# A change to a kernel

A Trainium2 kernel in raw Bass. Each change is traced through the code before it is run; then its result is given, and at the end why.

## The inputs

From the reference program:

~~~python
D_MODEL = 1024
BATCH = 1
SEQ = 256
DEPTH = 2
GRID_W = 64
CTX_LEN = 256
EPS = 1e-6
F_FLOOR = 1e-20
N_MOD = 6
HG_WIDTH = 512
HG_HEADS = 4
HG_DIM = HG_WIDTH // HG_HEADS
CHUNK = 16
SC_WIDTH = 512
SC_HALF = SC_WIDTH // 2
CONV_W = 3
IN_COLS = 5 * HG_WIDTH + 3 * SC_WIDTH
SPLITS = tuple(HG_WIDTH * i for i in range(1, 6)) + (5 * HG_WIDTH + SC_WIDTH, 5 * HG_WIDTH + 2 * SC_WIDTH)
PEER_HEADS = 8
PEER_QDIM = 256
PEER_HALF = PEER_QDIM // 2
N_KEYS = 128
N_EXPERTS = N_KEYS * N_KEYS
PEER_TOPK = 16
PEER_BLOCK = 128
N_MIXERS = 3
N_LAYERS_A = (DEPTH + 2) // N_MIXERS
N_LAYERS_B = (DEPTH + 1) // N_MIXERS
N_LAYERS_C = DEPTH // N_MIXERS
HEAD_DIM = 64
N_HEADS = D_MODEL // (2 * HEAD_DIM)
V_HEAD_DIM = 2 * HEAD_DIM
Q_BLOCK = 128
ROPE_THETA = 10000.0
D_FF = 4 * D_MODEL
HYENA_EMB_DIM = 33
HYENA_FILTER_ORDER = 64
HYENA_SHORT_WIDTH = 3
HYENA_DECAY_TARGET = 1e-2
HYENA_FAST_DECAY_PCT = 0.3
HYENA_SLOW_DECAY_PCT = 1.5
CONV_WIDTH = 31
NORM_EPS = 1e-6
LN_EPS = 1e-5
def setup_inputs(seed=0):
    out = dict(first_inputs(seed))
    for name, value in second_inputs(seed + 1).items():
        if name != "x":
            out[name + "_2"] = value
    return out
def setup_inputs(seed=0):
    import zlib
    import numpy as np
    out = dict(_drawn_inputs(seed))
    spreads = {}
    factors = {'ctx': 15.378,
     'c_ctx': 6.63,
     'norm_mlp_post_2': 2.872,
     'attn_lambda_2': 8.0,
     'attn_subln_2': 21.499,
     'hy_b_in_2': 4.31,
     'hy_b_short_2': 5.367,
     'hy_filt_freq_2': 3.697,
     'hy_b_out_2': 64.0,
     'norm_mix_pre_2': 2.779,
     'norm_mix_post_2': 2.839}
    for name, (base, spread) in spreads.items():
        noise = np.random.default_rng([zlib.crc32(name.encode()), seed]).standard_normal(out[name].shape)
        drawn = base * np.exp(spread * noise) if base else spread * noise
        out[name] = jnp.asarray(drawn.astype(out[name].dtype))
    for name, factor in factors.items():
        out[name] = (out[name] * factor).astype(out[name].dtype)
    return out
~~~

## The kernel

This version passes the check below. Parts that the changes do not touch are left out, as marked.

~~~python
from contextlib import ExitStack
import numpy as np
import concourse.bass as bass
from concourse import mybir
from concourse.alu_op_type import AluOpType as ALU
ACT = mybir.ActivationFunctionType
AX = mybir.AxisListType.X
F32 = mybir.dt.float32
F32R = mybir.dt.float32r
U32 = mybir.dt.uint32
U8 = mybir.dt.uint8
P = 128
T = 256
NT = T // P
D = 1024
# ... lines 16 to 18 left out
HEADS = 4
# ... lines 20 to 30 left out
EMB, ORDER = 33, 64
# ... lines 32 to 34 left out
TWO_PI = 2.0 * np.pi
ROUND = 1.5 * 2.0 ** 23
class Steps:
    def __init__(self, eng, sem):
        self.eng, self.sem, self.n = eng, sem, 0
    def do(self, ins):
        self.n += 1
        ins.then_inc(self.sem, 1)
    def settle(self):
        self.eng.wait_ge(self.sem, self.n)
class Linear:
    def __init__(self, src, n, g0, e0, gens, split, m0, count):
        self.src, self.n, self.g0, self.e0, self.gens = src, n, g0, e0, gens
        self.split, self.m0 = split, m0
        self.count = count
def program(nc, A, out):
# ... lines 51 to 57 left out
    def sem(name):
        return ctx.enter_context(nc.semaphore(name))
    with ctx:
        ring = sb("ring", [P, 2, KT, CW])
        xs = sb("xs", [P, NT, D])
        cs = sb("cs", [P, NT, D])
# ... lines 64 to 66 left out
        GAIN, SCALE, SHIFT = range(3)
        GATE = SCALE
        pgate = sb("pgate", [P, D])
# ... lines 70 to 74 left out
        states = sb("states", [P, 2, HEADS, P])
# ... lines 76 to 81 left out
        ARENA = 27776
        arena = sb("arena", [P, ARENA])
        W_HI = 2 * (FF // P) * T + NT * D
        hT_hi, hT_lo = rounded("hT_hi", [P, KT, T], "hT"), rounded("hT_lo", [P, KT, T], "hB")
        w_lo = rounded("w_lo", [P, 2, KT, CW], "ring")
        w_hi = rounded("w_hi", [P, 2, KT, CW], "arena", W_HI)
# ... lines 88 to 93 stand in the diff
                self.at = 0
            def take(self, *dims):
                n = int(np.prod(dims))
                flat = arena[:, self.at:self.at + n]
                self.at += n
                assert self.at <= ARENA, self.at
                if len(dims) == 1:
                    return flat
                names = "abcd"[:len(dims)]
                return flat.rearrange(f"p ({' '.join(names)}) -> p {' '.join(names)}",
                                      **{k: v for k, v in zip(names, dims)})
# ... lines 105 to 112 left out
        ring_done = sem("ring_done")
# ... lines 114 to 134 left out
        st_out = sem("st_out")
# ... lines 136 to 154 left out
        tab_in = sem("tab_in")
# ... lines 156 to 170 left out
        f_mm = sem("f_mm")
        f_arg = sem("f_arg")
        f_lin = sem("f_lin")
        f_red = sem("f_red")
# ... lines 175 to 180 stand in the diff
        vv_ready = sem("vv_ready")
        y_freq = sem("y_freq")
        conv_mm = sem("conv_mm")
# ... lines 184 to 191 left out
        def linear(src, n, gens=None, split=False):
# ... lines 193 to 282 left out
        MAIN = 13 * 1024
# ... lines 284 to 312 left out
        a.at = MAIN
# ... lines 314 to 336 left out
        assert a.at <= W_HI
        a.at = W_HI
        prob = a.take(2, 2, 2 * T)
        aT = a.take(2, 4, P)
        oN = a.take(NT, D)
        yA = oN
        a = Area()
        a.at = 2 * (FF // P) * T
        hid_sq = cs
        yM = cs
        a = Area()
        zT = a.take(24, T)
# ... lines 349 to 375 stand in the diff
            (convc[:, :, :, :], A["convT"]), (condS[:, :, :], A["condT"]),
            (cs[:, :, :], A["ctx"].rearrange("(t p) d -> p t d", p=P)),
# ... lines 378 to 380 left out
        att_tabs = [
            (cosT, A["rope_cos"].rearrange("(t p) d -> p t d", p=P)),
            (sinT.rearrange("p t c x f -> p t (c x f)"), A["rope_sin"].rearrange("(t p) d -> p t d", p=P)),
            (subln, A["attn_subln"].partition_broadcast(P)),
# ... lines 385 to 396 stand in the diff
        block = ctx.enter_context(nc.Block())
        def run(*stages):
# ... lines 399 to 401 left out
        RATE = (6, 5), (1, 1), (6, 5)
        def blend(parts, others):
            n = 0
            for part in parts:
                for _ in part:
                    yield
                    n += 1
                    if n % 3 == 0 and next(others, others) is not others:
                        yield
            for _ in others:
                yield
        def weave(p, rate, segment, segments, *stages):
            pieces = (x for stage in stages for x in stage)
            more, g, due = True, 0, 0
            while g <= ALLGRP:
                plain = NGRP - g % NGRP if g % NGRP >= 2 else 0
                if more or plain < 2:
                    segment(p, g)
                    g += 1
                    due += rate[0]
                    while more and due >= rate[1]:
                        due -= rate[1]
                        more = next(pieces, pieces) is not pieces
                else:
                    n = plain // 2 * 2
                    segments(p, g, n)
                    g += n
            run(pieces)
        def wall_at(eng, n):
            eng.drain().then_inc(wall, 1)
            eng.wait_ge(wall, 4 * (n + 1))
        @block.sync
        def _(sp):
            def chunk(L, c, i, u):
                g = L.g0 + u
                sp.wait_ge(ring_done, i * 2 + (g + 1))
                if L.split:
                    for q in range(QUARTERS):
                        ks = slice(q * KT // QUARTERS, (q + 1) * KT // QUARTERS)
                        sp.dma_start(ring[:, g % 2, ks, :], L.src(c)[:, ks, :]).then_inc(part_full[g % 2][q], 16)
                else:
                    sp.dma_start(ring[:, g % 2], L.src(c)).then_inc(ring_full[g % 2], 16)
# ... lines 444 to 451 left out
            def load_rows(name):
                if stage_no[name]:
                    sp.wait_ge(vec_used, stage_no[name])
                for row, src in rows[name]:
                    sp.dma_start(vec[:, row, :], src.partition_broadcast(P)).then_inc(vec_full, 16)
            def modulation(l):
                L = L_mod[l]
                with sp.Fori(0, L.n // 2) as i:
                    for u in range(2):
                        chunk(L, i * 2 + u, i, u)
                        sp.wait_ge(mod_stored[u], i * 16 + 16 * (6 * l + 1))
                        sp.dma_start(mod_io[0:2, u, :], A["b_mod4"][l, bass.ds(i * (2 * CW) + u * CW, CW)].partition_broadcast(2)
                                     ).then_inc(bias_in[u], 16)
            def modulated(l):
                for s in range(2):
                    sp.wait_ge(mod_stored[s], 16 * (6 * (l + 1) + 1))
            def peer_weights(name, p):
                load_rows(name)
                sp.dma_start(subk, A["subkT"][p // 2]).then_inc(subk_in, 16)
                weights(L_wq[p])
            modulation(0)
            modulated(0)
            for j, name in enumerate(("c0", "x0")):
# ... lines 475 to 479 left out
                modulation(j + 1)
            modulated(1)
# ... lines 482 to 487 stand in the diff
            weights(L_out[3])
            peer_weights("p_x1", 2)
            modulation(3)
# ... lines 491 to 511 left out
        def _(pe):
# ... lines 513 to 595 left out
            def modulation(l):
                L = L_mod[l]
                with pe.Fori(0, L.n // 2) as i:
                    for u in range(2):
                        s, e = enter(L, u, i, L.e0 + u), L.e0 + u
                        o = ps[0:2, 2 * (e % 2), :]
                        for k in range(KT):
                            mm = pe.matmul(o, condS[:, k, 2 * (l // 2):2 * (l // 2) + 2], ring[:, s, k, :],
                                           start=k == 0, stop=k == KT - 1)
                        mm.then_inc(ring_done, 1)
            def mixer(m):
                L = L_in[m]
                n = {0: 0, 1: 1, 3: 2}.get(m)
                def part(c, lo, hi):
# ... lines 610 to 659 left out
                if m != 2:
                    for h in range(HEADS):
# ... lines 662 to 665 left out
                        if m != 0:
                            if h == 0:
                                pe.wait_ge(st_out, 1 if m == 1 else 2)
# ... lines 669 to 734 left out
            def mlp(i):
                turn_norm(f"n_m{i}")
                features(L_up[i], hT)
                L = L_down[i]
                for c in range(8):
                    e = L.e0 + c // 4
# ... lines 741 to 746 stand in the diff
                turn_norm("n_" + name)
                mixer(j)
                turn_norm("p_" + name)
                peer(j)
# ... lines 751 to 756 stand in the diff
            peer(2)
            modulation(3)
# ... lines 759 to 761 left out
            wall_at(pe, 0)
# ... lines 763 to 770 left out
            tokens(L_ao, hT)
            wall_at(pe, 1)
# ... lines 773 to 806 stand in the diff
            pe.wait_ge(vv_ready, 1)
            for t in range(NT):
                for half in range(2):
                    for j in range(4):
                        mm = pe.transpose(ps[:, 4 + 2 * t + half, j * P:(j + 1) * P],
# ... lines 812 to 820 stand in the diff
                    for ft in range(NT):
                        mm = pe.matmul(o, Yf[:, part, ft, b * P:(b + 1) * P], idft[:, part, ft, :],
                                       start=part == 0 and ft == 0, stop=part == 1 and ft == NT - 1)
# ... lines 824 to 832 stand in the diff
            roots = [0]
            def root(col):
                roots[0] += 1
                act.wait_ge(ms_ready, roots[0])
                act.activation(stat[:, col:col + NT], stat[:, col:col + NT], ACT.Sqrt, bias=eps[:, 0:1]).then_inc(root_ready, 1)
# ... lines 838 to 849 left out
            def copy_features(L, c, dst, func=ACT.Copy):
                chunk_there(L, c)
                act.activation(dst.rearrange("p b t -> p (b t)"), pair(L.e0 + c), func).then_inc(bank_free, 1)
            def copy_tokens(L, c, dst):
                chunk_there(L, c)
                e = L.e0 + c
                act.activation(dst, ps[:, 2 * (e % 2):2 * (e % 2) + 2, :], ACT.Copy).then_inc(bank_free, 1)
            def split_high(L, c):
                s = (L.g0 + c) % 2
                for q in range(QUARTERS):
                    ks = slice(q * KT // QUARTERS, (q + 1) * KT // QUARTERS)
                    act.wait_ge(part_full[s][q], 16 * L.count[c])
                    act.activation(w_hi[:, s, ks, :], ring[:, s, ks, :], ACT.Copy).then_inc(high_done, 1)
            def turn(name, dst):
                r = turn_no[name]
                for q in range(4):
                    t, half = q // 2, q % 2
                    act.wait_ge(tr_done, 4 * r + q + 1)
                    act.activation(dst[:, 4 * half:4 * half + 4, t * P:(t + 1) * P],
                                   ps[:, 4 + q, :].rearrange("p (j t) -> p j t", j=4), ACT.Copy).then_inc(tr_out, 1)
# ... lines 870 to 879 left out
            def norm_pieces(name):
                root(0)
                yield
                turn_parts(name)
                yield
            def modulation(l):
                L = L_mod[l]
                for c in range(L.n):
                    s = c % 2
                    act.wait_ge(bank_free, L.e0 + c + 3)
                    act.dma_start(mods[l, :, c * CW:(c + 1) * CW], mod_io[0:2, s, :]).then_inc(mod_stored[s], 16)
                    yield
            def mixer(m):
                L = L_in[m]
                for c, s, k in ((0, SF, KF), (1, SB, KB)):
                    chunk_there(L, c)
                    act.activation(s.rearrange("p h t -> p (h t)"), pair(L.e0 + c), ACT.Sigmoid)
                    act.activation(k.rearrange("p h t -> p (h t)"), pair(L.e0 + c), ACT.Sigmoid,
                                   scale=-1.0).then_inc(bank_free, 1)
# ... lines 899 to 903 left out
                else:
# ... lines 905 to 923 left out
                    act.activation(ORS.rearrange("p h t -> p (h t)"), ps[:, 6:8, :].rearrange("p a b -> p (a b)"),
                                   ACT.Sqrt, bias=eps[:, 0:1]).then_inc(o_root, 1)
                    yield
                if m in (0, 2):
                    k = m // 2
                    act.wait_ge(kr_turned, k + 1)
                    act.activation(KRN.rearrange("p d s h k -> p (d s) (h k)"), ps[:, 4:8, :], ACT.Copy).then_inc(kr_out, 1)
                    yield
                    act.wait_ge(st_done, k + 1)
                    act.activation(states[:, :, :, :].rearrange("p d h v -> p d (h v)"), ps[:, 4:6, :],
                                   ACT.Copy).then_inc(st_out, 1)
# ... lines 935 to 943 left out
            def peer_part(p, n):
                t, q = n // PARTS, n % PARTS
                if q == 0:
# ... lines 947 to 949 left out
                    act.activation(sc.rearrange("p j k -> p (j k)"), ps[:, 4:8, :].rearrange("p a b -> p (a b)"),
                                   ACT.Copy).then_inc(score_out, 1)
# ... lines 952 to 959 left out
            def peer_parts(p):
                return [peer_part(p, n) for n in range(1, NT * PARTS)]
# ... lines 962 to 965 left out
            def segment(p, g):
                if g < ALLGRP:
                    gelu(ALLGRP * p, g)
            def segments(p, g, n):
# ... lines 970 to 972 left out
            def kv_pieces():
                for c, dst in enumerate((kcN[:, :, 0:CW], kcN[:, :, CW:D], vN[:, 0:NT, 0:CW], vN[:, 0:NT, CW:D])):
                    copy_tokens(L_kv, c, dst)
# ... lines 976 to 981 stand in the diff
                    act.wait_ge(s_bias, j + 1)
                    if j >= 2:
                        act.wait_ge(a_turned, j - 1)
                    for half in range(2):
                        act.activation(prob[:, par, half, :], ps[:, b + half, :], ACT.Exp, scale=AD ** -0.5,
                                       bias=a_small[:, par, half:half + 1],
# ... lines 988 to 992 left out
                act.activation(ao_ms, ao_ms, ACT.Sqrt, scale=1.0 / P, bias=eps[:, 0:1]).then_inc(ao_root, 1)
            def attention_out(j):
# ... lines 995 to 998 left out
                act.activation(aT[:, par].rearrange("p a b -> p (a b)"), ps[:, par, :], ACT.Copy).then_inc(a_out, 1)
# ... lines 1000 to 1002 left out
            def mlp(i):
                stream = [(L, c) for L in (L_up[i], L_down[i]) for c in range(8)]
                turn_norm(f"n_m{i}")
                L = L_up[i]
                for c in range(8):
                    n = 8 * i + c
                    sq = hid_sq[:, c % 2, :]
                    chunk_there(L, c)
                    if c >= 2:
                        act.wait_ge(hid, n - 1)
                    act.activation(sq, pair(L.e0 + c), ACT.Relu).then_inc(bank_free, 1)
                    act.wait_ge(bank_free, L.e0 + c + 3)
                    act.activation(sq, sq, ACT.Square).then_inc(sq_done, 1)
                    act.wait_ge(sq_done, n + 1)
                    act.activation(hid_hi[:, 4 * c:4 * c + 4, :].rearrange("p b t -> p (b t)"), sq, ACT.Copy).then_inc(hid_high, 1)
                    split_high(*stream[c + 2])
                L = L_down[i]
                for c in range(2, 8):
                    split_high(L, c)
                    if c in (5, 7):
                        b = 0 if c == 5 else 1
                        act.wait_ge(ring_done, L.g0 + 4 * b + 3 + 3)
                        e = L.e0 + b
                        act.activation(yM[:, :, b * CW:(b + 1) * CW], ps[:, 2 * (e % 2):2 * (e % 2) + 2, :],
                                       ACT.Copy).then_inc(bank_free, 1)
                root(2)
            act.wait_ge(lam_sums, 1)
            act.activation(lb[:, :, :, :], lb[:, :, :, :], ACT.Exp).then_inc(lam_exps, 1)
            run(modulation(0))
# ... lines 1032 to 1038 stand in the diff
            wall_at(act, 0)
            turn_norm("n_q")
            for c, dst in enumerate((qN[:, :, 0:CW], qN[:, :, CW:D], kxN[:, :, 0:CW], kxN[:, :, CW:D],
                                     vN[:, NT:, 0:CW], vN[:, NT:, CW:D])):
                copy_tokens(L_qkv, c, dst)
# ... lines 1044 to 1051 left out
                copy_tokens(L_ao, c, yA[:, :, c * CW:(c + 1) * CW])
            root(2)
            wall_at(act, 1)
# ... lines 1055 to 1074 stand in the diff
                e = L_hin.e0 + c
                for b in range(4):
                    j = 4 * c + b
                    ins = act.activation(zT[:, j, :], ps[:, 2 * (e % 2) + b // 2, (b % 2) * T:(b % 2 + 1) * T],
                                         ACT.Identity, bias=hyb[:, j:j + 1])
                ins.then_inc(bank_free, 1)
                after(L_hin, c)
            r = turn_no["vv"]
            for q in range(4):
                act.wait_ge(tr_done, 4 * r + q + 1)
# ... lines 1085 to 1093 stand in the diff
            roots = [0]
            dve.sem_inc(axpy_done, 2 * GROUP)
            dve.sem_inc(dot_done, GROUP)
# ... lines 1097 to 1100 left out
            st.do(dve.tensor_tensor(lb[:, 0], lb[:, 0], oml[:, 0], ALU.subtract))
            dve.tensor_tensor(lb[:, 1], lb[:, 1], oml[:, 0], ALU.subtract).then_inc(lam_sums, 1)
            dve.wait_ge(lam_exps, 1)
            st.do(dve.tensor_tensor(oml[:, 0], lb[:, 0], lb[:, 1], ALU.add))
# ... lines 1105 to 1117 left out
            def rms(src, col, junk):
                for t in range(NT):
                    ins = dve.tensor_tensor_reduce(junk[:, t, :], src[:, t, :], src[:, t, :], 1.0 / D, 0.0, ALU.mult,
                                                   ALU.add, stat[:, col + t:col + t + 1])
                ins.then_inc(ms_ready, 1)
# ... lines 1123 to 1126 left out
            def split_low(L, c):
                s = (L.g0 + c) % 2
                for q in range(QUARTERS):
                    ks = slice(q * KT // QUARTERS, (q + 1) * KT // QUARTERS)
                    dve.wait_ge(high_done, QUARTERS * (L.m0 + c) + q + 1)
                    dve.tensor_tensor(w_lo[:, s, ks, :], ring[:, s, ks, :], w_hi[:, s, ks, :].bitcast(F32),
                                      ALU.subtract).then_inc(low_done, 1)
            def turn_low(name):
                for q in range(4):
                    to = (slice(None), slice(4 * (q % 2), 4 * (q % 2) + 4), slice(q // 2 * P, (q // 2 + 1) * P))
                    dve.wait_ge(tr_out, 4 * turn_no[name] + q + 1)
                    dve.tensor_tensor(hT_lo[to], ps[:, 4 + q, :].rearrange("p (j t) -> p j t", j=4), hT_hi[to].bitcast(F32),
                                      ALU.subtract).then_inc(tr_low, 1)
# ... lines 1140 to 1147 left out
            def norm(name, src):
# ... lines 1149 to 1157 left out
                for t in range(NT):
                    dve.tensor_tensor(hN[:, t, :], hN[:, t, :], vec[:, SHIFT, :], ALU.add).then_inc(normed, 1)
# ... lines 1160 to 1162 left out
            def norm_pieces(name, src):
                norm(name, src)
                yield
                yield
            def gated(name, L, dst, tmp):
# ... lines 1168 to 1178 left out
                for t in range(NT):
                    ins = dve.tensor_tensor(dst[:, t, :], dst[:, t, :], tmp[:, t, :], ALU.add)
                    if t < NT - 1:
                        st.do(ins)
                ins.then_inc(resid, 1)
# ... lines 1184 to 1186 left out
            def post(name, y):
# ... lines 1188 to 1195 left out
                for t in range(NT):
                    ins = dve.tensor_tensor(xs[:, t, :], xs[:, t, :], hA[:, t, :], ALU.add)
                    if t < NT - 1:
                        st.do(ins)
                ins.then_inc(resid, 1)
# ... lines 1201 to 1204 left out
            def scan_update(l, queries, last):
# ... lines 1206 to 1219 left out
                for d in range(2):
                    left, right = [v[:, :, 0] for v in halves((SF, SB)[d])]
                    ins = dve.tensor_tensor(left, left, right, ALU.mult)
# ... lines 1223 to 1225 left out
            def mixer(m):
# ... lines 1227 to 1241 left out
                if m == 2:
                    yield
                    for lev in range(LEVELS):
# ... lines 1245 to 1247 left out
                        else:
                            scan_update(lev, False, lambda ins: ins.then_inc(scan_ready, 1))
# ... lines 1250 to 1261 left out
                for t in range(NT):
                    ins = dve.tensor_tensor(att[:, t, :, t * P:(t + 1) * P],
# ... lines 1264 to 1267 left out
                ins.then_inc(lev_ready, 1)
                yield
                for j in range(1, 8):
# ... lines 1271 to 1281 left out
                    scan_update(lev, True, lambda ins: ins.then_inc(lev_ready, 1))
# ... lines 1283 to 1288 left out
                scan_update(LEVELS - 1, True, lambda ins: ins.then_inc(scan_ready, 1))
# ... lines 1290 to 1325 left out
                name, dst, tmp = (("r_c0", cs, hA), ("r_x0", xs, hB), None, ("r_x1", xs, hA))[m]
# ... lines 1327 to 1347 left out
            def peer_part(p, n):
# ... lines 1349 to 1366 left out
                dve.tensor_tensor(top[:, h], top[:, h], z, ALU.subtract).then_inc(gate_sub, 1)
# ... lines 1368 to 1385 left out
                st.do(dve.tensor_scalar(eidx_f[:, r], sel[:, 0, r], float(PK), float(l * NEXP), ALU.mult, ALU.add))
                st.settle()
                st.do(dve.tensor_tensor(eidx_f[:, r], eidx_f[:, r], sel[:, 1, r], ALU.add))
# ... lines 1389 to 1395 left out
                dve.tensor_tensor(gates[:, par, t, r].rearrange("p (h k) -> p h k", h=HQ), top[:, h], z, ALU.mult).then_inc(picks, 1)
                dve.wait_ge(picks, PARTS * NT * p + n + 1)
# ... lines 1398 to 1403 stand in the diff
                dve.wait_ge(u_full[s], i * 32 + 16 * (K + u + 1))
                dve.tensor_tensor_reduce(ubuf[:, s, :], ubuf[:, s, :], peer_buf[p][:, t, :], 1.0, 0.0, ALU.mult,
                                         ALU.add, dots[:, col:col + 1]).then_inc(dot_done, 1)
# ... lines 1407 to 1412 left out
            def add_row(K, u, s, i):
# ... lines 1414 to 1419 left out
                if u % NGRP == 0 and s == 0:
                    ins = dve.tensor_scalar(acc, vbuf[:, v, :], c, None, ALU.mult)
                else:
                    ins = dve.scalar_tensor_tensor(acc, vbuf[:, v, :], c, acc, ALU.mult, ALU.add)
                ins.then_inc(axpy_done, 1)
# ... lines 1425 to 1435 left out
            def flush(p, t):
# ... lines 1437 to 1441 left out
                dst = peer_dst[p][:, t, :]
                ins = dve.tensor_tensor(dst, dst, acc, ALU.add)
# ... lines 1444 to 1446 left out
                else:
                    ins.then_inc(peer_out, 1)
                    dve.wait_ge(peer_out, p + 1)
            def segment(p, g):
# ... lines 1451 to 1453 left out
            def segments(p, g, n):
# ... lines 1455 to 1457 left out
            def modulation(l):
                L = L_mod[l]
                for c in range(L.n):
                    e, s = L.e0 + c, c % 2
                    dve.wait_ge(ring_done, L.g0 + c + 3)
                    dve.wait_ge(bias_in[s], 16 * (6 * l + c // 2 + 1))
                    dve.tensor_tensor(mod_io[0:2, s, :], mod_io[0:2, s, :], ps[0:2, 2 * (e % 2), :], ALU.add).then_inc(bank_free, 1)
                    yield
            def kv_pieces():
                for _ in range(5):
                    yield
            run(modulation(0))
# ... lines 1470 to 1476 stand in the diff
                yield from norm_pieces("n_kv", cs)
            weave(2, RATE[2], segment, segments, blend(peer_parts(2), modulation(3)), context_pieces(), kv_pieces())
            rms(xs, 0, hA)
            dve.wait_ge(vec_full, rows_in["final"])
            for t in range(NT):
                ins = dve.scalar_tensor_tensor(xs[:, t, :], xs[:, t, :], stat[:, t:t + 1], vec[:, GAIN, :], ALU.mult, ALU.mult)
                if t < NT - 1:
                    st.do(ins)
            ins.then_inc(resid, 1)
            dve.wait_ge(resid, resid_no["final"] + 1)
            dve.sem_inc(vec_used, 1)
            wall_at(dve, 0)
            norm("n_q", xs)
            dve.wait_ge(tab_in, 16 * N_ATT_TABS)
            for j in range(2):
                ins = dve.tensor_tensor_reduce(lam_tmp[:, j, :], lam_in[:, 2 * j, :], lam_in[:, 2 * j + 1, :], 1.0, 0.0,
                                               ALU.mult, ALU.add, stat[:, 8 + j:9 + j])
                if j == 0:
                    st.do(ins)
            ins.then_inc(lam_sums, 1)
            st.do(dve.tensor_scalar(subln, subln, 1.0 - LAM_INIT, None, ALU.mult))
            for src, e in ((qN, L_qkv.e0 + 1), (kxN, L_qkv.e0 + 3)):
# ... lines 1499 to 1501 left out
                for t in range(NT):
# ... lines 1503 to 1512 left out
                    dve.tensor_tensor(v, v, rope_tmp, ALU.add).then_inc(heads_in, 1)
                    dve.wait_ge(heads_in, (0 if src is qN else NT) + t + 1)
# ... lines 1515 to 1530 left out
            for j in range(NT * AH):
# ... lines 1532 to 1542 left out
                dve.scalar_tensor_tensor(prob[:, par, 0, :], prob[:, par, 1, :], a_small[:, par, 3:4], prob[:, par, 0, :],
                                         ALU.mult, ALU.add).then_inc(a_ready, 1)
# ... lines 1545 to 1555 left out
            wall_at(dve, 1)
            def mlp(i):
                stream = [(L, c) for L in (L_up[i], L_down[i]) for c in range(8)]
                norm(f"n_m{i}", xs)
                for c in range(8):
                    hs = slice(4 * c, 4 * c + 4)
                    dve.wait_ge(hid_high, 8 * i + c + 1)
                    dve.tensor_tensor(hid_lo[:, hs, :].rearrange("p b t -> p (b t)"), hid_sq[:, c % 2, :],
                                      hid_hi[:, hs, :].rearrange("p b t -> p (b t)").bitcast(F32), ALU.subtract).then_inc(hid, 1)
                    split_low(*stream[c + 2])
                for L, c in stream[10:]:
                    split_low(L, c)
                dve.wait_ge(bank_free, L_down[i].e0 + 2 + 2)
                post(f"m_{i}", yM)
# ... lines 1570 to 1608 stand in the diff
                for j in range(4 * c, 4 * c + 4):
                    st.do(dve.tensor_scalar(zc[:, j, :], zT[:, j, :], hysw[:, j, 1:2], hysb[:, j:j + 1], ALU.mult, ALU.add))
                st.settle()
                for tap in (0, 2):
                    to = slice(1, T) if tap == 0 else slice(0, T - 1)
                    fr = slice(0, T - 1) if tap == 0 else slice(1, T)
                    for j in range(4 * c, 4 * c + 4):
                        st.do(dve.scalar_tensor_tensor(zc[:, j, to], zT[:, j, fr], hysw[:, j, tap:tap + 1], zc[:, j, to],
                                                       ALU.mult, ALU.add))
                    st.settle()
                after(L_hin, c)
# ... lines 1620 to 1625 stand in the diff
            st.settle()
            st.do(dve.tensor_tensor(Yf[:, 0], Yf[:, 0], ytmp, ALU.add))
            st.do(dve.tensor_tensor(Yf[:, 1], vs, kr, ALU.mult))
            st.settle()
            st.do(dve.tensor_tensor(ytmp, vr, ki, ALU.mult))
            st.settle()
            dve.tensor_tensor(Yf[:, 1], Yf[:, 1], ytmp, ALU.subtract).then_inc(y_freq, 1)
            dve.wait_ge(conv_mm, 1)
            for b in range(KT):
                st.do(dve.scalar_tensor_tensor(vg[:, b, :], vg[:, b, :], hyd[:, b:b + 1],
                                               ps[:, 4 + b // 2, (b % 2) * T:(b % 2 + 1) * T], ALU.mult, ALU.add))
# ... lines 1637 to 1639 left out
            for c in range(2):
# ... lines 1641 to 1643 left out
                for t in range(NT):
                    ins = dve.tensor_tensor(yH[:, t, cols], ps[:, 2 * (e % 2) + t, :], vec[:, SHIFT, cols], ALU.add)
                    if t < NT - 1:
                        st.do(ins)
# ... lines 1648 to 1656 stand in the diff
            for dst, src in consts:
                pool.dma_start(dst, src).then_inc(consts_in, 16)
            def ask(p, t, K, u, col, i):
                n, hop = GROUP * (K + u), i * (SETS * GROUP)
                def row(buf, slot, table, s, used, full):
                    pool.wait_ge(used, hop + (n + s + 1))
                    pool.sem_inc(gathers_sent, 1)
                    at = bass.IndirectOffsetOnAxis(ap=row_no[:, u, s:s + 1], axis=0)
                    pool.indirect_dma_start(buf[:, slot, :], None, table, at).then_inc(full[slot], 16)
# ... lines 1666 to 1679 left out
            def gathers(p):
                if p:
                    pool.wait_ge(peer_out, p)
                pool.dma_start(pgate[:, :], PEER_GATE[p].partition_broadcast(P)).then_inc(pgate_in, 16)
# ... lines 1684 to 1697 left out
            wall_at(pool, 0)
            for dst, src in att_tabs:
                pool.dma_start(dst, src).then_inc(tab_in, 16)
            wall_at(pool, 1)
# ... lines 1702 to 1710 stand in the diff
def tables():
    f32 = np.float32
    c = {"ident": np.eye(P, dtype=f32), "mean_mat": np.full((P, P), 1.0 / P, f32)}
    c["eps"] = np.full((P, 1), EPS, f32)
    s, t = np.meshgrid(np.arange(P), np.arange(P), indexing="ij")
    m = np.zeros((P, 14, P), f32)
# ... lines 1717 to 1721 left out
    c["iota16"] = np.tile(np.arange(TOPK, dtype=f32), (P, 1))
    inv = f32(10000.0) ** (-np.arange(16, dtype=f32) / f32(16))
    pos = np.stack([np.arange(T) // GRID_W, np.arange(T) % GRID_W], 1).astype(f32)
    ang = pos[:, :, None] * inv[None, None, :].astype(f32)
    co, si = np.cos(ang).astype(f32), np.sin(ang).astype(f32)
# ... lines 1727 to 1733 left out
    tt = np.linspace(0.0, 1.0, T, dtype=f32)[:, None]
# ... lines 1735 to 1776 left out
    arrays, A = {}, {}
# ... lines 1778 to 1780 left out
        A[name] = nc.dram_tensor("in_" + name, v.shape, mybir.dt.from_np(v.dtype), kind="ExternalInput").ap()
# ... lines 1782 to 1785 left out
~~~

## The check

Each version is built for the chip and then run in the instruction-level simulator with its race detector on. The run must end, and the outputs must be finite and agree with the reference within bounds. A version can fail by a data race, a semaphore race, a deadlock, NaN or inf, wrong values, a read of memory that it has not written, or a refusal by the build. The simulator fills memory that was never written with NaN and refuses most reads of bytes that still belong to an earlier tile.

## Change 1, to the kernel above

~~~diff
--- before.py
+++ after.py
@@ -88,6 +88,7 @@
         hid_hi = rounded("hid_hi", [P, FF // P, T], "arena")
         hid_lo = rounded("hid_lo", [P, FF // P, T], "arena", FF // P * T)
         ps = ctx.enter_context(nc.psum_tensor("ps", [P, 8, 512], F32))
+        spectra = nc.dram_tensor("spectra", [2, T, D], F32, kind="Internal").ap()
         mods = nc.dram_tensor("mods", [4, 2, 6 * D], F32, kind="Internal").ap()
         class Area:
             def __init__(self):
@@ -175,6 +176,8 @@
         f_sin = sem("f_sin")
         f_h = sem("f_h")
         f_taps = sem("f_taps")
+        filt_in = sem("filt_in")
+        spec_out = sem("spec_out")
         f_pm = sem("f_pm")
         k_mm = sem("k_mm")
         k_out = sem("k_out")
@@ -349,27 +352,29 @@
         zc = a.take(24, T)
         Kf = a.take(2, NT, D)
         dft = mod_io[:, :, :].rearrange("p a b -> p (a b)").rearrange("p (c t f) -> p c t f", c=2, t=NT)
-        decay = pgate[:, :], states[:, :, :, :].rearrange("p d h v -> p (d h v)")
         assert a.at >= 2 * (FF // P) * T
-        f_out = a.take(2 * D)
-        idft = f_out[:, 0:2 * NT * T].rearrange("p (c t f) -> p c t f", c=2, t=NT)
+        idft = a.take(2, NT, T)
         assert a.at <= W_HI
         a.at = W_HI
         Vf = a.take(2, NT, D)
         vNat = a.take(NT, D)
         a.at = W_HI + 2 * KT * CW
-        f_emb, f_w = a.take(T), a.take(3, ORDER)
-        f_b = a.take(8)
         hyb = a.take(24)
         hysw = a.take(24, 3)
         hysb = a.take(24)
         hyd = a.take(KT)
-        taps = zT.rearrange("p a b -> p (a b)")[:, 0:NT * 2 * D].rearrange("p (t d) -> p t d", t=NT)
-        zrest = zc.rearrange("p a b -> p (a b)")
-        f_hid, f_x, f_n = [zrest[:, j * T:(j + 1) * T] for j in range(3)]
         Yf = zT.rearrange("p a b -> p (a b)")[:, 0:2 * NT * D].rearrange("p (c t d) -> p c t d", c=2, t=NT)
         ytmp = zT.rearrange("p a b -> p (a b)")[:, 2 * NT * D:3 * NT * D].rearrange("p (t d) -> p t d", t=NT)
         yH = Vf[:, 0]
+        a = Area()
+        taps = a.take(NT, 2 * D)
+        f_sum = a.take(NT, D)
+        f_spec = arena[:, a.at:a.at + 4 * D].rearrange("p (c d) -> p c d", c=2)
+        f_out, decay = a.take(2 * D), a.take(NT, D)
+        f_dft = a.take(2, NT, T)
+        f_emb, f_w, f_b = a.take(T), a.take(3, ORDER), a.take(8)
+        f_hid, f_x, f_n = a.take(T), a.take(T), a.take(T)
+        assert a.at <= MAIN
         consts = [
             (mask_f, A["masks"]), (ident[:, :], A["ident"]), (mean_mat[:, :], A["mean_mat"]),
             (eps[:, :], A["eps"]), (iota16[:, :], A["iota16"]), (lb[:, :, :, :], A["lbT"]),
@@ -385,12 +390,17 @@
             (lam_in.rearrange("p a d -> p (a d)"), A["attn_lambda"].partition_broadcast(P)),
         ]
         N_ATT_TABS = len(att_tabs)
-        hy_tabs = [
-            (dft, A["dft"].rearrange("c (t p) f -> p c t f", p=P)),
-            (decay[0], A["decay"][0:P]), (decay[1], A["decay"][P:T]),
+        filter_tabs = [
+            (f_dft, A["dft"].rearrange("c (t p) f -> p c t f", p=P)),
+            (decay, A["decay"].rearrange("(t p) d -> p t d", p=P)),
             (f_out[0:ORDER, :], A["hy_filt_w_out"]), (f_emb[0:EMB, :], A["filt_emb"]),
             (f_w[0:EMB, 0, :], A["hy_filt_w1"]), (f_w[0:ORDER, 1:3, :], A["hy_filt_w2"].rearrange("j i o -> i j o")),
             (f_b[0:ORDER, 0:4], A["filt_b"]),
+        ]
+        N_FILTER_TABS = len(filter_tabs)
+        hy_tabs = [
+            (dft, A["dft"].rearrange("c (t p) f -> p c t f", p=P)),
+            (idft, A["idft"].rearrange("c (t p) f -> p c t f", p=P)),
             (hyb, A["hy_bT"]), (hysw, A["hy_swT"]), (hysb, A["hy_sbT"]), (hyd, A["hy_dT"]),
         ]
         N_HY_TABS = len(hy_tabs)
@@ -482,6 +492,9 @@
             load_rows("n_c1")
             weights(L_in[2])
             load_rows("n_x1")
+            sp.wait_ge(st_out, 2)
+            for dst, src in filter_tabs:
+                sp.dma_start(dst, src).then_inc(filt_in, 16)
             sp.dma_start(cs[:, :, :], A["ctx_2"].rearrange("(t p) d -> p t d", p=P)).then_inc(ctx2_in, 16)
             weights(L_in[3])
             load_rows("r_x1")
@@ -741,6 +754,36 @@
                     s = enter(L, c, 0, e if c % 4 == 0 else None)
                     pe.wait_ge(hid, 8 * i + min(2 * (c % 4) + 2, 8))
                     split_tokens_chunk(s, e, (hid_hi, hid_lo), KT * (c % 4), c % 4 == 0, c % 4 == 3)
+            def spectrum(basis, srcs, n):
+                for part in range(2):
+                    if n or part:
+                        pe.wait_ge(k_out, 2 * n + part)
+                    for ft in range(NT):
+                        for c in range(2):
+                            for tt in range(NT):
+                                mm = pe.matmul(ps[:, 4 + 2 * ft + c, :], basis[:, part, tt, ft * P:(ft + 1) * P],
+                                               srcs[part](tt, c), start=tt == 0, stop=tt == NT - 1)
+                    mm.then_inc(k_mm, 1)
+            def filters():
+                pe.wait_ge(filt_in, 16 * N_FILTER_TABS)
+                for j in range(3):
+                    if j:
+                        pe.wait_ge(f_sin, j)
+                    n_in = EMB if j == 0 else ORDER
+                    pe.matmul(ps[0:ORDER, 4, 0:T], f_w[0:n_in, j, :], (f_emb if j == 0 else f_hid)[0:n_in, :],
+                              start=True, stop=True).then_inc(f_mm, 1)
+                pe.wait_ge(f_sin, 3)
+                for t in range(NT):
+                    if t:
+                        pe.wait_ge(f_taps, 1)
+                    for c in range(4):
+                        mm = pe.matmul(ps[:, 4 + c, :], f_hid[0:ORDER, t * P:(t + 1) * P], f_out[0:ORDER, c * 512:(c + 1) * 512],
+                                       start=True, stop=True)
+                    mm.then_inc(f_h, 1)
+                pe.wait_ge(f_pm, 1)
+                spectrum(f_dft, [lambda tt, c: taps[:, tt, c * 512:(c + 1) * 512],
+                                 lambda tt, c: taps[:, tt, D + c * 512:D + (c + 1) * 512]], 0)
+                pe.wait_ge(k_out, 2)
             pe.wait_ge(cond_ready, 1)
             modulation(0)
             for j, name in enumerate(("c0", "x0")):
@@ -751,6 +794,7 @@
                 modulation(j + 1)
             turn_norm("n_c1")
             mixer(2)
+            filters()
             turn_norm("n_x1")
             mixer(3)
             turn_norm("p_x1")
@@ -773,34 +817,6 @@
             mlp(0)
             wall_at(pe, 2)
             pe.wait_ge(tab_in, 16 * (N_ATT_TABS + N_HY_TABS))
-            for j in range(3):
-                if j:
-                    pe.wait_ge(f_sin, j)
-                n_in = EMB if j == 0 else ORDER
-                pe.matmul(ps[0:ORDER, 4, 0:T], f_w[0:n_in, j, :], (f_emb if j == 0 else f_hid)[0:n_in, :],
-                          start=True, stop=True).then_inc(f_mm, 1)
-            pe.wait_ge(f_sin, 3)
-            for t in range(NT):
-                if t:
-                    pe.wait_ge(f_taps, 1)
-                for c in range(4):
-                    mm = pe.matmul(ps[:, 4 + c, :], f_hid[0:ORDER, t * P:(t + 1) * P], f_out[0:ORDER, c * 512:(c + 1) * 512],
-                                   start=True, stop=True)
-                mm.then_inc(f_h, 1)
-            def spectrum(srcs, n):
-                for part in range(2):
-                    if n or part:
-                        pe.wait_ge(k_out, 2 * n + part)
-                    for ft in range(NT):
-                        for c in range(2):
-                            for tt in range(NT):
-                                mm = pe.matmul(ps[:, 4 + 2 * ft + c, :], dft[:, part, tt, ft * P:(ft + 1) * P],
-                                               srcs[part](tt, c), start=tt == 0, stop=tt == NT - 1)
-                    mm.then_inc(k_mm, 1)
-            pe.wait_ge(f_pm, 1)
-            spectrum([lambda tt, c: taps[:, tt, c * 512:(c + 1) * 512],
-                      lambda tt, c: taps[:, tt, D + c * 512:D + (c + 1) * 512]], 0)
-            wall_at(pe, 3)
             turn_norm("n_h")
             features(L_hin, hT)
             r = turn_no["vv"]
@@ -812,9 +828,9 @@
                                           zc[:, 16 + 4 * half + j, t * P:(t + 1) * P], ident[:, :])
                     mm.then_inc(tr_done, 1)
             pe.wait_ge(tr_out, 4 * (r + 1))
-            spectrum([lambda tt, c: vNat[:, tt, c * 512:(c + 1) * 512]] * 2, 1)
+            spectrum(dft, [lambda tt, c: vNat[:, tt, c * 512:(c + 1) * 512]] * 2, 1)
             pe.wait_ge(y_freq, 1)
-            pe.wait_ge(tab_in, 16 * (N_ATT_TABS + N_HY_TABS + 1))
+            pe.wait_ge(tab_in, 16 * (N_ATT_TABS + N_HY_TABS))
             for b in range(KT):
                 o = ps[:, 4 + b // 2, (b % 2) * T:(b % 2 + 1) * T]
                 for part in range(2):
@@ -824,9 +840,9 @@
             mm.then_inc(conv_mm, 1)
             pe.wait_ge(vv_ready, 2)
             tokens(L_hout, hT)
+            wall_at(pe, 3)
+            mlp(1)
             wall_at(pe, 4)
-            mlp(1)
-            wall_at(pe, 5)
         @block.scalar
         def _(act):
             st = Steps(act, act_step)
@@ -976,6 +992,28 @@
                     yield
                 turn("kc", kT[:, :, 0:T])
                 yield
+            def filter_pieces():
+                act.wait_ge(filt_in, 16 * N_FILTER_TABS)
+                act.wait_ge(f_arg, 1)
+                yield
+                for j in range(3):
+                    act.wait_ge(f_mm, j + 1)
+                    act.activation(f_x[0:ORDER, :], ps[0:ORDER, 4, 0:T], ACT.Identity, scale=f_b[0:ORDER, 3:4],
+                                   bias=f_b[0:ORDER, 4 + j:5 + j]).then_inc(f_lin, 1)
+                    yield
+                    act.wait_ge(f_red, j + 1)
+                    act.activation(f_hid[0:ORDER, :], f_x[0:ORDER, :], ACT.Sin).then_inc(f_sin, 1)
+                    yield
+                yield
+                yield
+                yield
+                for part in range(2):
+                    act.wait_ge(k_mm, part + 1)
+                    act.activation(f_spec[:, part], ps[:, 4:8, :].rearrange("p a b -> p (a b)"), ACT.Copy).then_inc(k_out, 1)
+                    act.wait_ge(k_out, part + 1)
+                    act.dma_start(spectra[part].rearrange("(t p) d -> p t d", p=P),
+                                  f_spec[:, part].rearrange("p (t d) -> p t d", t=NT)).then_inc(spec_out, 16)
+                    yield
             def attention():
                 for j in range(NT * AH):
                     b, par = 4 + 2 * (j % 2), j % 2
@@ -1032,7 +1070,8 @@
             run(norm_pieces("n_c0"), mixer(0), norm_pieces("p_c0"), peer_queries(0), peer_part(0, 0))
             weave(0, RATE[0], segment, segments, blend(peer_parts(0), modulation(1)), norm_pieces("n_x0"), mixer(1), norm_pieces("p_x0"),
                   peer_queries(1), peer_part(1, 0))
-            weave(1, RATE[1], segment, segments, blend(peer_parts(1), modulation(2)), norm_pieces("n_c1"), mixer(2))
+            weave(1, RATE[1], segment, segments, blend(peer_parts(1), modulation(2)), norm_pieces("n_c1"), mixer(2), filter_pieces())
+            act.wait_ge(spec_out, 32)
             run(norm_pieces("n_x1"), mixer(3), norm_pieces("p_x1"), peer_queries(2), peer_part(2, 0))
             weave(2, RATE[2], segment, segments, blend(peer_parts(2), modulation(3)), norm_pieces("n_kv"), kv_pieces())
             root(0)
@@ -1055,20 +1094,11 @@
             mlp(0)
             wall_at(act, 2)
             act.wait_ge(tab_in, 16 * (N_ATT_TABS + N_HY_TABS))
-            act.wait_ge(f_arg, 1)
-            for j in range(3):
-                act.wait_ge(f_mm, j + 1)
-                act.activation(f_x[0:ORDER, :], ps[0:ORDER, 4, 0:T], ACT.Identity, scale=f_b[0:ORDER, 3:4],
-                               bias=f_b[0:ORDER, 4 + j:5 + j]).then_inc(f_lin, 1)
-                act.wait_ge(f_red, j + 1)
-                act.activation(f_hid[0:ORDER, :], f_x[0:ORDER, :], ACT.Sin).then_inc(f_sin, 1)
             def spectrum(dst, n):
                 for part in range(2):
                     act.wait_ge(k_mm, 2 * n + part + 1)
                     act.activation(dst[:, part].rearrange("p t (c d) -> p (t c) d", c=2), ps[:, 4:8, :],
                                    ACT.Copy).then_inc(k_out, 1)
-            spectrum(Kf, 0)
-            wall_at(act, 3)
             turn_norm("n_h")
             for c in range(6):
                 chunk_there(L_hin, c)
@@ -1085,9 +1115,9 @@
                 act.activation(vNat[:, q // 2, (q % 2) * 512:(q % 2 + 1) * 512], ps[:, 4 + q, :], ACT.Copy).then_inc(tr_out, 1)
             spectrum(Vf, 1)
             root(2)
+            wall_at(act, 3)
+            mlp(1)
             wall_at(act, 4)
-            mlp(1)
-            wall_at(act, 5)
         @block.vector
         def _(dve):
             st = Steps(dve, dve_step)
@@ -1398,6 +1428,47 @@
                 yield
             def peer_parts(p):
                 return [peer_part(p, n) for n in range(1, NT * PARTS)]
+            def filter_pieces():
+                dve.wait_ge(filt_in, 16 * N_FILTER_TABS)
+                dve.tensor_scalar(f_b[0:ORDER, 4:7], f_b[0:ORDER, 0:3], f_b[0:ORDER, 3:4], None, ALU.mult).then_inc(f_arg, 1)
+                yield
+                hi = float(np.float32(TWO_PI))
+                lo = float(np.float32(TWO_PI - np.float64(np.float32(TWO_PI))))
+                fx, fn = f_x[0:ORDER, :], f_n[0:ORDER, :]
+                for j in range(3):
+                    yield
+                    dve.wait_ge(f_lin, j + 1)
+                    st.do(dve.tensor_scalar(fn, fx, 1.0 / TWO_PI, ROUND, ALU.mult, ALU.add))
+                    st.settle()
+                    st.do(dve.tensor_scalar(fn, fn, ROUND, None, ALU.subtract))
+                    st.settle()
+                    st.do(dve.scalar_tensor_tensor(fx, fn, -hi, fx, ALU.mult, ALU.add))
+                    st.settle()
+                    st.do(dve.scalar_tensor_tensor(fx, fn, -lo, fx, ALU.mult, ALU.add))
+                    st.settle()
+                    dve.tensor_scalar(fx, fx, -float(np.float32(np.pi)), float(np.float32(np.pi)), ALU.max, ALU.min).then_inc(f_red, 1)
+                    yield
+                for t in range(NT):
+                    dve.wait_ge(f_h, t + 1)
+                    for part in range(2):
+                        ins = dve.tensor_tensor(taps[:, t, part * D:(part + 1) * D],
+                                                ps[:, 4 + 2 * part:6 + 2 * part, :].rearrange("p a b -> p (a b)"),
+                                                decay[:, t, :], ALU.mult)
+                        if part == 0:
+                            st.do(ins)
+                    ins.then_inc(f_taps, 1)
+                    yield
+                dve.wait_ge(f_taps, NT)
+                st.do(dve.memset(taps[0:1, 0, D:2 * D], 0.0))
+                st.settle()
+                st.do(dve.tensor_tensor(f_sum, taps[:, :, 0:D], taps[:, :, D:2 * D], ALU.add))
+                st.settle()
+                st.do(dve.tensor_tensor(taps[:, :, D:2 * D], taps[:, :, D:2 * D], taps[:, :, 0:D], ALU.subtract))
+                st.settle()
+                dve.tensor_copy(taps[:, :, 0:D], f_sum).then_inc(f_pm, 1)
+                yield
+                yield
+                yield
             peer_buf, peer_dst = (hA, hB, hA), (cs, xs, xs)
             def dot(p, t, K, u, s, i):
                 col = (u % 2) * GROUP + s
@@ -1470,7 +1541,7 @@
             run(norm_pieces("n_c0", cs), mixer(0), norm_pieces("p_c0", cs), peer_queries(0), peer_part(0, 0))
             weave(0, RATE[0], segment, segments, blend(peer_parts(0), modulation(1)), norm_pieces("n_x0", xs), mixer(1), norm_pieces("p_x0", xs),
                   peer_queries(1), peer_part(1, 0))
-            weave(1, RATE[1], segment, segments, blend(peer_parts(1), modulation(2)), norm_pieces("n_c1", cs), mixer(2))
+            weave(1, RATE[1], segment, segments, blend(peer_parts(1), modulation(2)), norm_pieces("n_c1", cs), mixer(2), filter_pieces())
             run(norm_pieces("n_x1", xs), mixer(3), norm_pieces("p_x1", xs), peer_queries(2), peer_part(2, 0))
             def context_pieces():
                 dve.wait_ge(ctx2_in, 16)
@@ -1570,39 +1641,6 @@
             mlp(0)
             wall_at(dve, 2)
             dve.wait_ge(tab_in, 16 * (N_ATT_TABS + N_HY_TABS))
-            dve.tensor_scalar(f_b[0:ORDER, 4:7], f_b[0:ORDER, 0:3], f_b[0:ORDER, 3:4], None, ALU.mult).then_inc(f_arg, 1)
-            hi = float(np.float32(TWO_PI))
-            lo = float(np.float32(TWO_PI - np.float64(np.float32(TWO_PI))))
-            fx, fn = f_x[0:ORDER, :], f_n[0:ORDER, :]
-            for j in range(3):
-                dve.wait_ge(f_lin, j + 1)
-                st.do(dve.tensor_scalar(fn, fx, 1.0 / TWO_PI, ROUND, ALU.mult, ALU.add))
-                st.settle()
-                st.do(dve.tensor_scalar(fn, fn, ROUND, None, ALU.subtract))
-                st.settle()
-                st.do(dve.scalar_tensor_tensor(fx, fn, -hi, fx, ALU.mult, ALU.add))
-                st.settle()
-                st.do(dve.scalar_tensor_tensor(fx, fn, -lo, fx, ALU.mult, ALU.add))
-                st.settle()
-                dve.tensor_scalar(fx, fx, -float(np.float32(np.pi)), float(np.float32(np.pi)), ALU.max, ALU.min).then_inc(f_red, 1)
-            for t in range(NT):
-                dve.wait_ge(f_h, t + 1)
-                for part in range(2):
-                    ins = dve.tensor_tensor(taps[:, t, part * D:(part + 1) * D],
-                                            ps[:, 4 + 2 * part:6 + 2 * part, :].rearrange("p a b -> p (a b)"),
-                                            decay[t], ALU.mult)
-                    if part == 0:
-                        st.do(ins)
-                ins.then_inc(f_taps, 1)
-            dve.wait_ge(f_taps, NT)
-            st.do(dve.memset(taps[0:1, 0, D:2 * D], 0.0))
-            st.settle()
-            st.do(dve.tensor_tensor(ytmp, taps[:, :, 0:D], taps[:, :, D:2 * D], ALU.add))
-            st.settle()
-            st.do(dve.tensor_tensor(taps[:, :, D:2 * D], taps[:, :, D:2 * D], taps[:, :, 0:D], ALU.subtract))
-            st.settle()
-            dve.tensor_copy(taps[:, :, 0:D], ytmp).then_inc(f_pm, 1)
-            wall_at(dve, 3)
             norm("n_h", xs)
             for c in range(6):
                 dve.wait_ge(bank_free, L_hin.e0 + c + 3)
@@ -1620,6 +1658,7 @@
             x0, x1, vg = zc[:, 0:8, :], zc[:, 8:16, :], zc[:, 16:24, :]
             dve.tensor_tensor(vg, vg, x1, ALU.mult).then_inc(vv_ready, 1)
             dve.wait_ge(k_out, 4)
+            dve.wait_ge(tab_in, 16 * (N_ATT_TABS + N_HY_TABS + 1))
             kr, ki, vr, vs = Kf[:, 0], Kf[:, 1], Vf[:, 0], Vf[:, 1]
             st.do(dve.tensor_tensor(Yf[:, 0], vr, kr, ALU.mult))
             st.do(dve.tensor_tensor(ytmp, vs, ki, ALU.mult))
@@ -1648,9 +1687,9 @@
                 ins.then_inc(bank_free, 1)
             dve.wait_ge(bank_free, L_hout.e0 + 2 + 2)
             post("o_1", yH)
+            wall_at(dve, 3)
+            mlp(1)
             wall_at(dve, 4)
-            mlp(1)
-            wall_at(dve, 5)
         @block.gpsimd
         def _(pool):
             st = Steps(pool, pool_step)
@@ -1702,9 +1741,9 @@
             for dst, src in hy_tabs:
                 pool.dma_start(dst, src).then_inc(tab_in, 16)
             wall_at(pool, 2)
-            wall_at(pool, 3)
-            pool.dma_start(idft, A["idft"].rearrange("c (t p) f -> p c t f", p=P)).then_inc(tab_in, 16)
-            for n in (4, 5):
+            pool.wait_ge(spec_out, 32)
+            pool.dma_start(Kf, spectra.rearrange("c (t p) d -> p c t d", p=P)).then_inc(tab_in, 16)
+            for n in (3, 4):
                 wall_at(pool, n)
             pool.dma_start(out.rearrange("b (t p) d -> p (b t) d", p=P), xs[:, :, :]).then_inc(stored, 16)
             pool.wait_ge(stored, 16)
~~~

### Trace

1. The diff, hunk by hunk.
 - DRAM `spectra` [2,T,D] and semaphores `filt_in`, `spec_out` are added.
 - The arena layout is redrawn: `idft` gets its own place, and the filter scratch becomes a new Area from 0.
 - `hy_tabs` is split into `filter_tabs` and a shorter `hy_tabs` that holds `dft`, `idft` and four small tables.
 - SP waits `st_out` 2 and loads `filter_tabs`.
 - PE gets `spectrum(basis, ...)` and `filters()` after `mixer(2)`; the late filter block and one wall go, and the `idft` wait drops its `+ 1`.
 - ACT and DVE get `filter_pieces()` in weave 1; ACT stores to `spectra` and waits `spec_out` 32.
 - DVE waits `tab_in` at `+ 1` before it reads `Kf`.
 - Pool drops `wall_at(pool, 3)`, waits `spec_out` 32 and loads `Kf` with `tab_in`. Walls are renumbered to 0..4.

2. Arena, early scratch. In floats per partition: `taps` 0..4096, `f_sum` 4096..6144, `f_out` 6144..8192, `decay` 8192..10240, `f_dft` 10240..11264, `f_emb`+`f_w`+`f_b` 456 to 11720, three of 256 to 12488. MAIN is 13312, so the assert holds. `f_spec` covers 6144..10240, aliasing `f_out` and `decay`. Which mixer buffers lie below MAIN is in lines left out.

3. Does ACT overwrite `f_out` while PE reads it? The last `f_out` matmul increments `f_h` to 2, DVE waits it and later gives `f_pm`, PE waits `f_pm` 1 before `k_mm`, and ACT waits `k_mm` 1. `decay` is last read before `f_pm`. The chain orders both aliases.

4. Does the SP load hit mixer 2's live data? `sp.wait_ge(st_out, 2)` needs ACT's copy of the states for m == 2, which follows `st_done` from PE's last state matmul. Printed m == 2 work on DVE precedes that through `scan_ready`. Nothing printed uses the low arena later in mixer 2.

5. PSUM banks 4..7 in `filters()`. PE waits `filt_in` 16*8, and SP issued those after `st_out` 2, so ACT's reads of banks 4 and 5 are over. The three small matmuls write bank 4 and each later one waits `f_sin` j, after ACT's bank read. For t=0 banks 4..7 follow `f_sin` 3; t=1 waits `f_taps` 1, where DVE's part 0 read came earlier in DVE's in-order queue. Spectrum part 0 follows `f_pm`; part 1 waits `k_out` 1; PE ends with `k_out` 2. No two engines share a bank unordered here.

6. Piece alignment in the weave. ACT yields 1+6+3+2 = 12, DVE 1+6+2+3 = 12. ACT piece 2 gives `f_lin` 1; DVE piece 3 waits it and gives `f_red` 1; ACT piece 3 waits that. DVE piece 7 gives `f_red` 3, ACT piece 7 the sine; DVE pieces 8 and 9 wait `f_h`, piece 10 gives `f_pm`, and ACT pieces 11 and 12 wait `k_mm`. Each wait points to the same or an earlier piece of the other engine, so no cycle with the segments follows.

7. Values. ACT writes `f_spec[:, part]` as banks 4..7 in order 2*ft+c, 2048 columns, which is (t d). The store maps (t p) d, and the reload `c (t p) d -> p c t d` restores `Kf`'s shape [P,2,NT,D]. ACT waits its own `k_out` part+1 before the DMA. `k_out` reaches 2 early, then 4 with `Vf`; PE's `2 * n + part` gives 2 and 3. These counts agree.

8. Reuse after the filter. ACT waits `spec_out` 32 before `norm_pieces("n_x1")`. DVE's norm needs `root_ready` from ACT, so mixer 3's stores in the arena come after the DMA reads of `f_spec`.

9. Late layout. `zT` 0..6144, `zc` 6144..12288, `Kf` 12288..16384, `idft` 16384..17408, W_HI 18432. `Kf` overlies the end of `hid_lo`. Pool issues its load after wall 2, which PE reaches only after `mlp(0)`. `idft` loads during `mlp(0)` at 16384, above `hid_lo`. These hold.

10. Now `tab_in`. Before, Pool issued `hy_tabs`, passed wall 2, then `wall_at(pool, 3)`, and only then the extra DMA. PE, ACT and DVE reached wall 3 only after their wait for `16 * (N_ATT_TABS + N_HY_TABS)`, so the extra increment could not enter that wait. Now Pool runs `wall_at(pool, 2)`, `wait_ge(spec_out, 32)` and the `Kf` DMA with `then_inc(tab_in, 16)`. `spec_out` has been 32 since weave 1, so it delays nothing.

11. Does anything make the six `hy_tabs` land before the `Kf` DMA starts? Pool never waits on `tab_in`. `wall_at` is `eng.drain().then_inc(wall, 1)`, an engine drain; the Trainium skill describes drain as waiting for the engine to go idle, and data landing is signalled by the DMA's own semaphore. The other engines' own waits before wall 2 do not name these tables: DVE waits only `16 * N_ATT_TABS`. So no printed line orders the two, if that drain leaves Pool's DMAs in flight.

12. Counts. Let N = N_ATT_TABS + 6. PE, ACT and DVE wait 16*N after wall 2, while `Kf` may be adding up to 16*(N+1). If a table were still in flight when `Kf` starts, the sum 16*N could come from `Kf`'s 16 plus all tables but one, or from a mix of partial increments. The Trainium skill's DMA page says that DMAs sharing a semaphore can satisfy a wait with a later DMA's engine completions, and that the same queue does not order completion. In that case `idft` would be read by PE and `hyb` by ACT behind a wait that does not prove they landed.

13. Could the later `+ 1` wait repair this? DVE's wait for 16*(N+1) covers all seven, but only DVE, and only before `Kf`. ACT's `hyb` reads and DVE's `hysw` reads come earlier. PE's second wait is again for 16*N; `y_freq` does order PE's `idft` reads behind DVE's full wait, so that one closes. If a table could still be in flight, the three first waits stay ambiguous.

14. Weighing. The filter move, aliases, banks and counts hold in the printed lines. The suspected fault is the `tab_in` wait, if the `Kf` increment can meet it once wall 3 is gone. In time the tables probably land long before, during `mlp(0)`, so values would likely be right; a detector that judges by order alone should report the semaphore. The forecast is a semaphore race on `tab_in`, with some doubt whether the detector takes same-queue DMAs as ordered.

Verdict before the run: it fails with a semaphore race (chance of passing: 21 in 100).

### Result

The version passed the check. It also gave the right result on a Trainium2 chip.

## Why change 1 passed

A near version failed with a data race:

~~~text
RaceCondition: Single-core race (core 0)
WRITE(arena) without proper synchronization with prior op READ(arena) that updates spec_out to 16, but this WRITE only waited on spec_out >= 0. The prior op is SDMA packets on HWDGE queue of Activation (qActDynamicHW) engines 0,1,2,3,4,5,6,7,8,9,10,11,12,13,14,15 (#36 on engine 0).
Prior Instruction I-7135 : ACT DMACopy wait:S[k_out]>=1 out=[dt.float32@spectra_set:[[1024, 128], [131072, 2], [1, 1024]]] in=[dt.float32@arena_set:[[27776, 128], [1024, 2], [1, 1024]]] queue=qActDynamicHW mode=Copy oob_is_err=True cce_op=AluOpType.bypass single_packet=False ant_dge_precooked=True  update:S[spec_out]+=16
[cut]
~~~

From that version to this one:

~~~diff
--- before.py
+++ after.py
@@ -370,9 +370,9 @@
         taps = a.take(NT, 2 * D)
         f_sum = a.take(NT, D)
+        f_spec = arena[:, a.at:a.at + 4 * D].rearrange("p (c d) -> p c d", c=2)
         f_out, decay = a.take(2 * D), a.take(NT, D)
         f_dft = a.take(2, NT, T)
         f_emb, f_w, f_b = a.take(T), a.take(3, ORDER), a.take(8)
         f_hid, f_x, f_n = a.take(T), a.take(T), a.take(T)
-        f_spec = taps
         assert a.at <= MAIN
         consts = [
@@ -1072,4 +1072,5 @@
                   peer_queries(1), peer_part(1, 0))
             weave(1, RATE[1], segment, segments, blend(peer_parts(1), modulation(2)), norm_pieces("n_c1"), mixer(2), filter_pieces())
+            act.wait_ge(spec_out, 32)
             run(norm_pieces("n_x1"), mixer(3), norm_pieces("p_x1"), peer_queries(2), peer_part(2, 0))
             weave(2, RATE[2], segment, segments, blend(peer_parts(2), modulation(3)), norm_pieces("n_kv"), kv_pieces())
~~~

The easiest place to break is the spectra store. `act.dma_start(spectra[part]...)` reads `f_spec` in the arena after ACT has moved on, and a later stage, likely mixer 3, writes that arena next. `act.wait_ge(spec_out, 32)` stands before ACT's `norm_pieces("n_x1")`, so `root(0)` and the `tr_out` increments that PE needs for mixer 3 follow both stores.

The near version lacked that line. Its message names the part-0 store (`wait:S[k_out]>=1`, a read of `arena`) and a write that "only waited on spec_out >= 0". The write is cut off; mixer 3 is likely.

The near version also had `f_spec = taps`. There `f_spec[:, 0]` is `taps[:, 0, :]`, whose second half PE still reads in part 1, while ACT waits only `k_mm` 1. PE's part 1 waits `k_out` 1, which ACT's write gives, so this overwrite is ordered: it would give wrong values, not a race. It is read from the code and was not reported. Here `f_spec` is 6144..10240, over `f_out` and `decay`, whose last reads precede `f_pm`.

The reload of `Kf` is closed by Pool's `wait_ge(spec_out, 32)`, by wall 2 after `mlp(0)`, and by DVE's `tab_in` wait at `+ 1`. The deciding rule, from the DMA skill page and the message, is that a DMA's source is free for a compute engine's write only once its completion is proved, here by a wait on its completion semaphore.

The trace in hindsight. Steps 10 to 12 went wrong as a forecast. "So no printed line orders the two" led straight to a reported semaphore race on `tab_in`. It was wrongly assumed that completion order is not proved here.

The printed order is `hy_tabs` on Pool, then `wall_at(pool, 2)`, which Pool passes only after PE, ACT and DVE have reached wall 2 behind `mlp(0)`, then the `Kf` DMA on the same queue. That likely rules out the mixed count of step 12; step 14 held only that the tables probably land long before. Which property the checker accepted is not shown. A shared queue alone does not order the completions of two DMAs across engines; a mixed count was not seen.

Steps 3 and 8 closed the real hazards. Step 8 leaned on the DVE norm's unprinted body. ACT's own mixer 3 writes follow its `spec_out` wait in program order; for the other engines the order runs through `root(0)` and `tr_out`, whose waits are partly in lines left out. Step 5 miscounted: `filter_tabs` holds seven loads, so PE waits 16 * 7 on `filt_in`, not 16 * 8; the ordering it argued does not depend on that number.

To carry over. When a DMA store is added from scratch that a compute engine later overwrites, check that a wait on its completion semaphore precedes that reuse, and that the staging buffer does not overlay operands still being read. Before calling a shared-semaphore order unproved, check each line that separates the DMAs, drains and walls included.
